# A change to a kernel

A Trainium2 kernel in raw Bass. Each change is traced through the code before it is run; then its result is given, and at the end why.

## The inputs

From the reference program:

~~~python
D_MODEL = 1024
BATCH = 1
SEQ = 256
DEPTH = 2
GRID_W = 64
CTX_LEN = 256
N_MIXERS = 2
N_SUB = 3
D_FF = 2816
MACARON_W = 0.5
NORM_EPS = 1e-6
GDN_DK = 128
GDN_DV = 128
GDN_HEADS = D_MODEL // GDN_DV
GDN_CONV = 5
GDN_CHUNK = 64
GDN_IN = 4 * D_MODEL + 4 * GDN_HEADS
DIFF_HD = 64
DIFF_VD = 2 * DIFF_HD
DIFF_HEADS = D_MODEL // DIFF_VD
DIFF_IN = 3 * D_MODEL
Q_BLOCK = 128
ROPE_BASE = 10000.0
N_GDN = (DEPTH + 1) // 2
N_DIFF = DEPTH // 2
kernel_name = 'hybrid_gdn_diffattn_macaron_dit'
F32 = jnp.float32
_drawn_inputs = setup_inputs
def setup_inputs(seed: int = 0) -> dict:
    key = jax.random.key(seed)
    ks = jax.random.split(key, 24)
    nrm = jax.random.normal
    D = D_MODEL
    dt = jnp.exp(jax.random.uniform(ks[12], (N_GDN, 2, GDN_HEADS), F32, math.log(1e-3), math.log(1e-1)))
    return {
        'x': nrm(ks[0], (BATCH, SEQ, D), F32),
        'c': nrm(ks[1], (BATCH, D), F32),
        'ctx': nrm(ks[2], (BATCH, CTX_LEN, D), F32),
        'c_ctx': nrm(ks[3], (D,), F32),
        'w_mod': nrm(ks[4], (DEPTH, D, N_SUB * 3 * D), F32) * (0.5 * D ** -0.5),
        'b_mod': nrm(ks[5], (DEPTH, N_SUB * 3 * D), F32) * 0.02,
        'norm_pre': 1.0 + 0.02 * nrm(ks[6], (DEPTH, N_SUB, D), F32),
        'norm_post': 1.0 + 0.02 * nrm(ks[7], (DEPTH, N_SUB, D), F32),
        'ffn_w_in': nrm(ks[8], (DEPTH, 2, D, 2 * D_FF), F32) * D ** -0.5,
        'ffn_w_out': nrm(ks[9], (DEPTH, 2, D_FF, D), F32) * D_FF ** -0.5,
        'gdn_w_in': nrm(ks[10], (N_GDN, D, GDN_IN), F32) * D ** -0.5,
        'gdn_conv': nrm(ks[11], (N_GDN, GDN_CONV, 3 * D), F32) * GDN_CONV ** -0.5,
        'gdn_A_log': jnp.log(jax.random.uniform(ks[13], (N_GDN, 2, GDN_HEADS), F32, 1.0, 16.0)),
        'gdn_dt_bias': dt + jnp.log(-jnp.expm1(-dt)),
        'gdn_o_gain': 1.0 + 0.02 * nrm(ks[14], (N_GDN, GDN_DV), F32),
        'gdn_w_out': nrm(ks[15], (N_GDN, D, D), F32) * D ** -0.5,
        'diff_w_in': nrm(ks[16], (N_DIFF, D, DIFF_IN), F32) * D ** -0.5,
        'diff_lambda': nrm(ks[17], (N_DIFF, 4, DIFF_HD), F32) * 0.1,
        'diff_subln': 1.0 + 0.02 * nrm(ks[18], (N_DIFF, DIFF_VD), F32),
        'diff_w_out': nrm(ks[19], (N_DIFF, D, D), F32) * D ** -0.5,
    }
def setup_inputs(seed=0):
    import zlib
    import numpy as np
    out = dict(_drawn_inputs(seed))
    spreads = {}
    factors = {'norm_pre': 4.066,
     'norm_post': 5.508,
     'gdn_o_gain': 8.0,
     'diff_lambda': 5.719,
     'diff_subln': 8.0}
    for name, (base, spread) in spreads.items():
        noise = np.random.default_rng([zlib.crc32(name.encode()), seed]).standard_normal(out[name].shape)
        drawn = base * np.exp(spread * noise) if base else spread * noise
        out[name] = __import__('jax').numpy.asarray(drawn.astype(out[name].dtype))
    for name, factor in factors.items():
        out[name] = (out[name] * factor).astype(out[name].dtype)
    return out
~~~

## The kernel

This version passes the check below. Parts that the changes do not touch are left out, as marked.

~~~python
import math
from contextlib import ExitStack, contextmanager
import numpy as np
import concourse.bass as bass
from concourse import mybir
F32 = mybir.dt.float32
ALU = mybir.AluOpType
ACT = mybir.ActivationFunctionType
AX_X = mybir.AxisListType.X
ds = bass.ds
P = 128
D = 1024
KC = D // P
LAT = 256
CTX = 256
TOK = CTX + LAT
DFF = 2816
FC = DFF // P
# ... lines 19 to 21 left out
TAPS = 5
# ... lines 23 to 25 left out
NC = TOK // P
EPS = 1e-6
# ... lines 28 to 33 left out
SLOTS = 4
UNIT = FC * P
MSLOTS = 4
MVEC = DEPTH * NSUB * 3
ROWS = {"norms": 96, "conv": 3 * KC * TAPS, "b_mod0": 72, "b_mod1": 72, "cond": 18}
# ... lines 39 to 41 left out
FAST = [0, 2, 3]
AHEAD = 4
N_SUMS = 7
MOD_FIRST = 2
# ... lines 46 to 51 left out
def post_event(n, v):
    return 2 * n + (1 - v) if n < 4 else n + 4
def pre_event(n, v):
    return 2 * n + (1 - v) if n < 5 else 10
# ... lines 56 to 84 left out
    at, places = 0, {}
# ... lines 86 to 89 left out
class Steps:
# ... lines 91 to 99 left out
    def loop(self, count, stride):
        with self.eng.Fori(0, count) as i:
            before = self.n
            self.i, self.stride = i, stride
            yield i
# ... lines 105 to 111 stand in the diff
 prod1_done prod2_done prod3_done prod4_done prod5_done prod6_done prod7_done
 p1_copied u2_copied u4_copied gate1_done gate2_done
 c11_added c21_added c22_added act1_done act2_done sums_made w_sums_made
 out_squared ssq_added post_sum post_rooted post_recip post_root y_scaled
 x_squared x_summed pre_sum pre_rooted pre_recip pre_root h_scaled h_ready
# ... lines 117 to 122 left out
 first_turned first_copied p1_done p1_masked y_done y_updated t_turned t_copied
 v_turned v_scaled k_turned k_copied
 ks_done r_done w_done vs_done vo_done s_done s_updated o_done o_scaled o_turned
# ... lines 126 to 132 stand in the diff
                    diff_w_in, diff_lambda, diff_subln, diff_w_out, consts, out):
    places, n_const = constant_places()
    unit0, group0 = [], []
# ... lines 136 to 142 left out
    with ExitStack() as ctx:
        def sb(name, shape):
            return ctx.enter_context(nc.sbuf_tensor(name, shape, F32))
        S = {name: ctx.enter_context(nc.semaphore(name)) for name in SEMAPHORES}
        w_landed = [ctx.enter_context(nc.semaphore(f"w_landed{i}")) for i in range(SLOTS)]
        m_landed = [ctx.enter_context(nc.semaphore(f"m_landed{i}")) for i in range(MSLOTS)]
        bank = ctx.enter_context(nc.psum_tensor("bank", [P, 8, 512], F32))
        cst = sb("cst", [P, n_const])
        xs = sb("xs", [P, KC, TOK])
        hs = sb("hs", [P, KC, TOK])
# ... lines 153 to 161 left out
        rt = sb("rt", [P, 8])
        lamv = sb("lamv", [P, 8])
# ... lines 164 to 167 left out
        eps_col = sb("eps_col", [P, 4])
# ... lines 169 to 184 left out
        ident, ones = k_("ident"), k_("ones")
        flat_big = big[:, :, :].rearrange("p a b -> p (a b)")
# ... lines 187 to 270 left out
        rows_of = [slice(0, HALF), slice(HALF, P)]
        def half_of(t, i):
            return slice(t * P + i * HALF, t * P + (i + 1) * HALF)
        def packed_half(t):
            return slice(t * HALF, (t + 1) * HALF)
# ... lines 276 to 278 left out
            for i in range(1, HEADS + 3):
                one_round(head(i), head(i - 1), head(i - 2), head(i - 3))
        def in_blocks(a):
# ... lines 282 to 288 stand in the diff
        conv_col = prm[:, names.index("conv"), :]
        cond_col = prm[:, names.index("cond"), :]
        side = [slice(CTX, TOK), slice(0, CTX)]
        block = ctx.enter_context(nc.Block())
        def slot(s, k, width):
            return ring[:, s % SLOTS, 0:k * width].rearrange("p (k n) -> p k n", k=k)
# ... lines 295 to 298 left out
        a11, a12 = even(hs[:, :, 0:CTX]), odd(hs[:, :, 0:CTX])
        a21, a22 = even(hs[:, :, CTX:TOK]), odd(hs[:, :, CTX:TOK])
# ... lines 301 to 305 left out
        def _(sp):
            sp.dma_start(cst[:, 0:2 * P], consts[:, 0:2 * P]).then_inc(S["consts_landed"], 16)
# ... lines 308 to 315 left out
                (rows_in[16:17, 4, :], gdn_o_gain),
                (rows_in[17:18, 4, :], diff_subln),
            ]
# ... lines 319 to 331 stand in the diff
                             ).then_inc(w_landed[s % SLOTS], 16)
            for n, (kind, l, j) in enumerate(SUBS):
                u = unit0[n]
                if kind == "ffn":
                    w_in, w_out = ffn_w_in[l, j // 2], ffn_w_out[l, j // 2]
                    with sp.Fori(0, FC // 4) as it:
# ... lines 338 to 349 left out
                else:
                    w_in, w_out = (gdn_w_in[0], gdn_w_out[0]) if kind == "gdn" else (diff_w_in[0], diff_w_out[0])
                    parts = [0, D, 2 * D, 3 * D] if kind == "gdn" else [D, 0, 2 * D]
                    uo = u
                    for i, at in enumerate(parts):
# ... lines 355 to 357 left out
                        if kind == "gdn" and i == 0:
                            sp.wait_ge(S["m_summed"], len(MOD_SUMMED[0]))
                            sp.dma_start(cst[:, 2 * P:], consts[:, 2 * P:]).then_inc(S["consts_landed"], 16)
                            load(w_in, uo, uo, KC, 4 * HEADS, 4 * D)
# ... lines 362 to 370 stand in the diff
                with pool.Fori(0, 9) as v:
                    for k in range(KC):
                        pool.wait_ge(S["mod_taken"], l * 9 * KC + v * KC + k + 1)
                        pool.dma_start(mring[:, k % MSLOTS, :], w_mod[l, k * P:(k + 1) * P, ds(v * D, D)]
                                       ).then_inc(m_landed[k % MSLOTS], 16)
# ... lines 376 to 412 left out
            pool.wait_ge(S["consts_landed"], 32)
# ... lines 414 to 423 left out
        def _(pe):
            mm = nc.tensor.matmul
            turn = nc.tensor.transpose
            pe.wait_ge(S["consts_landed"], 16)
# ... lines 428 to 441 stand in the diff
                    pe.wait_ge(S["m_rows_copied"], i + 1)
                for q in range(4):
                    last = mm(bank[32 * q:32 * q + 2, 4, 0:256], cond[:, k, :],
                              mring[:, k % MSLOTS, q * 256:(q + 1) * 256], start=(k == 0), stop=(k == KC - 1))
                last.then_inc(S["mod_taken"], 1)
            def mod_sum(i):
# ... lines 448 to 450 left out
                pe.wait_ge(S["mod_taken"], (i + 1) * KC + MSLOTS)
# ... lines 452 to 456 left out
            def mod_turn(i):
                pe.wait_ge(S["m_rows_copied"], i + 2)
                turn(bank[:, 5, 0:P], mrow[:, 0:P], ident)
                turn(bank[:, 5, P:2 * P], mrow[:, P:2 * P], ident).then_inc(S["m_turned"], 1)
            def unit_wait(unit, s):
                s %= SLOTS
                pe.wait_ge(w_landed[s], (unit - s) * (16 // SLOTS) + 16)
            def group(g, r, w, rhs, cols=TOK, rows=P, starts=False, ready=None):
                pe.wait_ge(S["acc_freed"], g + 1)
                n_k = w.shape[1]
                for k in range(n_k):
# ... lines 468 to 470 left out
                    if k == 0 and starts:
                        last.then_inc(S["unit_started"], 1)
                last.then_inc(S["acc_done"], 1)
            def post_sum(e):
                pe.wait_ge(S["out_squared"], e * KC + KC)
                pe.wait_ge(S["ssq_added"], (e + 1) * (KC - 1))
                pe.wait_ge(S["x_updated"], KC + 4 * e)
                at = (e % 2) * LAT if e < 8 else LAT
                for t in range(2):
                    last = mm(bank[:, 6, t:t + 1], ssq[:, at + t * P:at + (t + 1) * P], ones[:, 0:1], start=True, stop=True)
                last.then_inc(S["post_sum"], 1)
            def pre_sum(p):
                pe.wait_ge(S["x_summed"], (p + 1) * 3)
                pe.wait_ge(S["h_scaled"], p * 4)
                for t in range(2):
                    for a in range(2):
                        last = mm(bank[:, 7, t:t + 1], ssx[:, a, t * P:(t + 1) * P], ones[:, 0:1], start=(a == 0), stop=(a == 1))
                last.then_inc(S["pre_sum"], 1)
            def post_spread(e):
                pe.wait_ge(S["post_recip"], e + 1)
                for t in range(2):
                    last = mm(bank[:, 6, LAT + t * P:LAT + (t + 1) * P], rt[:, 2 + t:3 + t].to_broadcast([P, P]), ident,
                              start=True, stop=True)
                last.then_inc(S["post_root"], 1)
            def pre_spread(p):
                pe.wait_ge(S["pre_recip"], p + 1)
                for t in range(2):
                    last = mm(bank[:, 7, LAT + t * P:LAT + (t + 1) * P], rt[:, 6 + t:7 + t].to_broadcast([P, P]), ident,
                              start=True, stop=True)
# ... lines 500 to 513 stand in the diff
                    for k in range(4):
                        mod_unit(i, 4 * half + k)
                def first_four():
                    e = post_event(n - 1, 0)
                    p = pre_event(n, 0)
                    def half(q, cols, v):
                        g = g0 + q
                        w = slot(u0 + q // 2, KC, 256)[:, :, (q % 2) * P:(q % 2 + 1) * P]
                        for k in range(KC):
                            if q == 0:
                                pe.wait_ge(S["h_ready"], pre_event(n, v) * KC + k + 1)
                            last = mm(bank[:, g % 4, cols], w[:, k, :], hs[:, k, cols], start=(k == 0), stop=(k == KC - 1),
                                      skip_group_check=True)
                            if k == 0 and (v, q) in ((1, 0), (0, 2)):
                                last.then_inc(S["unit_started"], 1)
# ... lines 529 to 533 left out
                    for q in range(4):
                        if q % 2 == 0:
                            unit_wait(u0 + q // 2, u0 + q // 2)
                        pe.wait_ge(S["acc_freed"], g0 + q + 1)
# ... lines 538 to 541 left out
                    for q in range(4):
                        half(q, side[0], 0).then_inc(S["acc_done"], 1)
                if n in FAST:
# ... lines 545 to 556 left out
                    def ahead_p1(j):
                        if j % 2 == 0:
                            unit_wait(u0 + j, u0 + j)
                        pe.wait_ge(S["acc_freed"], g0 + j + 1)
                        b11 = weights(u0 + j // 2 * 2)[0]
                        product(j, b11, j % 2, a11, True, first="unit_started" if j == 0 else None,
                                need=(lambda k: pe.wait_ge(S["h_ready"], pre_event(n, 1) * KC + 2 * k + 1)) if j == 0 else None
                                ).then_inc(S["prod1_done"], 1)
                    def ahead_p2(j, between=None):
                        pe.wait_ge(S["p1_copied"], before + j + 1)
                        if j == 0:
                            pe.wait_ge(S["h_ready"], (pre_event(n, 1) + 1) * KC)
# ... lines 569 to 639 left out
                    uo, go = u0 + FC, g0
                    def out_group(at, q, v, cols):
                        g = go + at * KC + q
                        r = at * 4 + q
                        if at:
                            starts, unit = q > 0, uo + r
                        else:
                            starts, unit = q < 5, uo + q
                        unit_wait(unit, unit)
                        pe.wait_ge(S["acc_freed"], g + 1)
                        if at == 0 and q == 0:
                            pe.wait_ge(S["act1_done"], before + FC - 1)
                        if at == 0 and q == 3:
                            pe.wait_ge(S["c21_added"], before + FC)
                        if at == 1 and q == 0:
                            pe.wait_ge(S["act2_done"], before + FC)
                        w = slot(unit, FC, P)
                        for k in range(FC):
                            if at == 0 and q == 0 and k == FC - 1:
                                pe.wait_ge(S["act1_done"], before + FC)
                            last = mm(bank[:, g % 4, 0:LAT], w[:, k, :], big[:, k, cols], start=(k == 0), stop=(k == FC - 1))
                            if k == 0 and starts:
                                last.then_inc(S["unit_started"], 1)
                        last.then_inc(S["acc_done"], 1)
                if n == 5:
# ... lines 665 to 686 left out
                    uo, go = u0 + FC, g0 + 2 * FC
                    def out_group(at, q, v, cols):
                        g = go + q
                        unit = uo + q
                        unit_wait(unit, unit)
                        pe.wait_ge(S["acc_freed"], g + 1)
                        w = slot(unit, FC, P)
                        for k in range(FC):
                            if q == 0 and k >= FC - 2:
                                pe.wait_ge(S["acc_freed"], go + 2 * (k - (FC - 2)) + 2)
                            last = mm(bank[:, g % 4, 0:LAT], w[:, k, :], big[:, k, cols], start=(k == 0), stop=(k == FC - 1))
                            if k == 0:
                                last.then_inc(S["unit_started"], 1)
                        last.then_inc(S["acc_done"], 1)
                if kind != "ffn":
                    first_four()
                if kind == "gdn":
# ... lines 704 to 774 left out
                    def first_turns(g):
                        for d in range(2):
# ... lines 777 to 779 left out
                            src = yy[g % 2][:, 0, :] if d == 0 else tt_[:, 1, :]
# ... lines 781 to 914 left out
                    uo, go = u0 + 17, g0 + 33
                    def out_group(at, q, v, cols):
                        r = q // 2
                        unit_wait(uo + r, uo + r)
                        group(go + at * KC + q, go + q, slot(uo + r, KC, 256)[:, :, (q % 2) * P:(q % 2 + 1) * P],
                              lambda k: big[:, 2 * KC + k, cols], cols=LAT,
                              starts=(q == 0) if at == 0 else (q % 2 == 0 and q > 0))
                if kind == "diff":
# ... lines 923 to 942 left out
                    for r in range(4):
                        ux = u0 + 8 + r
                        unit_wait(ux, ux)
                        for t in range(NC):
                            g = g0 + 16 + 4 * r + t
                            pe.wait_ge(S["acc_freed"], g + 1)
                            for k in range(KC):
                                last = mm(bank[:, g % 4, 0:256], hs[:, k, t * P:(t + 1) * P], slot(ux, KC, 256)[:, k, :],
                                          start=(k == 0), stop=(k == KC - 1))
                                if k == 0 and t == 0:
                                    last.then_inc(S["unit_started"], 1)
# ... lines 954 to 988 left out
                    pe.wait_ge(S["acc_freed"], g0 + 32 + 4)
# ... lines 990 to 1000 left out
                    uo, go = u0 + 12, g0 + 32
                    def out_group(at, q, v, cols):
                        r = q // 2
                        unit_wait(uo + r, uo + r)
                        group(go + q, go + q, slot(uo + r, KC, 256)[:, :, (q % 2) * P:(q % 2 + 1) * P],
                              lambda k: big[:, 3 * KC + k, 0:LAT], cols=LAT, starts=(q % 2 == 0))
                if n < 4:
                    e, p = post_event(n, 1), pre_event(n + 1, 1)
                    chain = {0: lambda: post_sum(e), 1: lambda: post_spread(e), 4: lambda: pre_sum(p), 5: lambda: pre_spread(p)}
                    def mods(s):
                        for u, i in enumerate(MOD_SUMMED.get(n, [])):
                            if SUM_AHEAD_OF[u] == s:
                                mod_sum(i)
                            if TURN_AHEAD_OF[u] == s:
                                mod_turn(i)
                    for q in range(KC):
                        mods(q)
                        out_group(0, q, 1, side[1])
                    for q in range(KC):
                        mods(KC + q)
# ... lines 1021 to 1042 stand in the diff
            steps = Steps(act, S["act_steps"])
            def inv_root(dst, src, eps, scale):
                steps.link(fn(dst, src, ACT.Ln, bias=eps, scale=scale))
                return fn(dst, dst, ACT.Exp, scale=-0.5)
            act.wait_ge(S["params_ready"], len(ROWS))
            fn(cond[:, :, :].rearrange("p k v -> p v k"),
               cond_col[:, 0:16].rearrange("p (v k) -> p v k", v=2), ACT.Silu).then_inc(S["cond_ready"], 1)
            def post_rooted(e):
                act.wait_ge(S["post_sum"], e + 1)
# ... lines 1052 to 1058 stand in the diff
                       ).then_inc(S["x_squared"], 1)
            def pre_rooted(p):
                act.wait_ge(S["pre_sum"], p + 1)
                fn(rt[:, 4:6], bank[:, 7, 0:2], ACT.Sqrt, bias=eps_col[:, 0:1], scale=1.0 / D).then_inc(S["pre_rooted"], 1)
            def affine(n, v, ks):
                p, m = pre_event(n, v), SUBS[n][1] * 9 + SUBS[n][2] * 3
                act.wait_ge(S["m_ready"], m + 2)
                act.wait_ge(S["scales_ready"], 2 * n + 1)
                for k in ks:
                    act.wait_ge(S["h_scaled"], p * 4 + k // 2 + 1)
                    fn(hs[:, k, side[v]], hs[:, k, side[v]], ACT.Identity, bias=modv[:, m, v, k:k + 1],
                       scale=pre_scale[:, n, v, k:k + 1]).then_inc(S["h_ready"], 1)
            def copy_p1(n, j):
                act.wait_ge(S["prod1_done"], FAST.index(n) * FC + j + 1)
                fn(p1c[j], bank[:, (group0[n] + j) % 4, 0:LAT], ACT.Copy).then_inc(S["p1_copied"], 1)
# ... lines 1074 to 1080 left out
            for n, (kind, l, j) in enumerate(SUBS):
                g0 = group0[n]
                if n in FAST:
# ... lines 1084 to 1087 left out
                    def copy_u4(j, c):
                        act.wait_ge(S["prod5_done"], before + j + 1)
                        fn(u4c[c % 2], x_bank(c), ACT.Copy).then_inc(S["u4_copied"], 1)
# ... lines 1091 to 1093 left out
                    def pair(j, c, short=False):
                        if not short or c:
                            copy_u4(j - 1, c + 3)
                        if not short:
                            act.wait_ge(S["prod1_done"], before + j + 1)
                            fn(p1c[c], x_bank(c), ACT.Copy).then_inc(S["p1_copied"], 1)
# ... lines 1100 to 1107 left out
                        fn(u2c[c % 2], x_bank(c), ACT.Copy).then_inc(S["u2_copied"], 1)
# ... lines 1109 to 1124 left out
                    go = g0
                if n == 5:
                    width, jj0 = LAT, 0
                    def gates(i, r):
                        for jj in range(2):
                            act.wait_ge(S["acc_done"], g0 + i * 4 + jj + 1)
                            act.wait_ge(S["acc_freed"], g0 + i * 4 + 2 * jj + 2)
# ... lines 1132 to 1135 left out
                    go = g0 + 2 * FC
                if kind == "gdn":
                    def conv_chunk(i, q):
                        g = g0 + i * KC + q + (1 if i else 0)
                        act.wait_ge(S["acc_done"], g + 1)
                        fn(conv_in[:, q % 2, :, PAD:PAD + LAT], bank[:, g % 4, :].rearrange("p (s t) -> p s t", s=2),
                           ACT.Copy).then_inc(S["acc_freed"], 1)
# ... lines 1143 to 1257 left out
                    go = g0 + 33
                if kind == "diff":
# ... lines 1260 to 1267 left out
                    for r in range(4):
                        for t in range(NC):
                            g = g0 + 16 + 4 * r + t
                            act.wait_ge(S["acc_done"], g + 1)
                            fn(v_rows[:, t, r * 256:(r + 1) * 256], bank[:, g % 4, 0:256], ACT.Copy).then_inc(S["acc_freed"], 1)
                    nc.scalar.preload_act_table_set("natural_log_exp_and_others")
                    act.wait_ge(S["lam_exp"], 1)
                    fn(lamv[:, 2:4], lamv[:, 0:2], ACT.Exp).then_inc(S["lam_exp"], 1)
# ... lines 1276 to 1283 left out
                    def copy_a(h, ts):
                        for t in ts:
# ... lines 1286 to 1288 left out
                            fn(at_[:, :, t * P:(t + 1) * P], bank[:, 2 + t, :].rearrange("p (k q) -> p k q", k=NC),
                               ACT.Copy).then_inc(S["a_copied"], 1)
# ... lines 1291 to 1296 left out
                    def root(h):
                        of("attn_sum", h, 1, 1)
                        inv_root(rat[h % 2], bank[:, h % 2, LAT:2 * LAT], eps_col[:, 0:1], 1.0 / P).then_inc(S["attn_root"], 1)
# ... lines 1300 to 1313 left out
                    go = g0 + 32
                def evacuate(at, q, v):
# ... lines 1316 to 1322 left out
                    fn(hs[:, chunk, side[v]], bank[:, g % 4, 0:LAT], ACT.Copy, scale=post_scale[:, n, v, chunk:chunk + 1]
                       ).then_inc(S["acc_freed"], 1)
# ... lines 1325 to 1341 left out
                if n < 5:
# ... lines 1343 to 1351 left out
                        pre_rooted(p)
                        nc.scalar.preload_act_table(ACT.Silu)
                    else:
# ... lines 1355 to 1369 stand in the diff
            steps.did(v_.memset(one_of_two[:, 1:2], 1.0))
# ... lines 1371 to 1382 stand in the diff
                else:
                    dve.wait_ge(S["mod_taken"], i * KC + (MSLOTS + KC))
                v_.tensor_copy(mrow[:, :], bank[:, 4, 0:256]).then_inc(S["m_rows_copied"], 1)
            def mod_steps(n, first, count):
                some = MOD_SUMMED[n]
                for at in range(first, first + count):
# ... lines 1389 to 1391 left out
                    if i > some[0] and k == 2:
                        mod_rows(i - 1)
# ... lines 1394 to 1398 left out
                    dve.wait_ge(m_landed[k % MSLOTS], i * (KC * 16 // MSLOTS) + (k // MSLOTS + 1) * 16)
                    if k == 0 and SUMMED.index(i) > 1:
                        dve.wait_ge(S["m_summed"], SUMMED.index(i) - 1)
                    for v in range(2):
# ... lines 1403 to 1405 left out
                        else:
                            if v == 0:
                                dve.wait_ge(S["m_scaled"], SUMMED.index(i) * KC + k)
                            else:
                                dve.wait_ge(S["mod_taken"], i * KC + MSLOTS + k)
                            last = v_.scalar_tensor_tensor(acc[:, v, :], w, cond[:, k, v:v + 1], acc[:, v, :], ALU.mult, ALU.add)
                        last.then_inc(S["mod_taken" if v else "m_scaled"], 1)
            def mod_columns(i, l):
                dve.wait_ge(S["m_turned"], i + 1)
                turned = bank[:, 5, 0:256].rearrange("p (t q v) -> p v q t", t=2, q=4)[:, 0:2]
                bias = b_mod_col[l][:, ds((i - l * 9) * KC, KC)].rearrange("p (q t) -> p q t", t=2)
                for v in range(2):
                    last = v_.tensor_tensor(modv[:, ds(i, 1), v, :].rearrange("p o (q t) -> p (o q) t", t=2),
                                            turned[:, v], bias, ALU.add)
                last.then_inc(S["m_ready"], 1)
# ... lines 1421 to 1434 left out
            def post_recip(e):
                dve.wait_ge(S["post_rooted"], e + 1)
                v_.reciprocal(rt[:, 2:4], rt[:, 0:2]).then_inc(S["post_recip"], 1)
            def update(e, v):
                dve.wait_ge(S["post_root"], e + 1)
                r = bank[:, 6, LAT:TOK].unsqueeze(1).to_broadcast([P, 2, LAT])
                for jx in range(5):
# ... lines 1442 to 1444 left out
                    if jx:
                        y = hs[:, 2 * jx - 2:2 * jx, side[v]]
                        x_ = xs[:, 2 * jx - 2:2 * jx, side[v]]
                        dve.wait_ge(S["y_scaled"], e * 4 + jx)
                        v_.tensor_tensor(x_, x_, y, ALU.add).then_inc(S["x_updated"], 1)
            def x_sums(p, js):
                for jx in js:
                    dve.wait_ge(S["x_squared"], p * 4 + jx + 1)
                    if jx > 1:
                        dve.wait_ge(S["x_summed"], p * 3 + jx - 1)
                    v_.tensor_tensor(ssx, ssx, xsq[jx % 2], ALU.add).then_inc(S["x_summed"], 1)
            def pre_recip(p):
                dve.wait_ge(S["pre_rooted"], p + 1)
                v_.reciprocal(rt[:, 6:8], rt[:, 4:6]).then_inc(S["pre_recip"], 1)
            def h_scale(p, v):
                dve.wait_ge(S["pre_root"], p + 1)
                r = bank[:, 7, LAT:TOK].unsqueeze(1).to_broadcast([P, 2, LAT])
                for jx in range(4):
                    v_.tensor_tensor(hs[:, 2 * jx:2 * jx + 2, side[v]], xs[:, 2 * jx:2 * jx + 2, side[v]], r, ALU.mult
                                     ).then_inc(S["h_scaled"], 1)
            def weight_sum(fast, half, unit, t):
# ... lines 1466 to 1468 left out
                for v in range(2):
                    s = (u + 2 * half + v) % SLOTS
                    dve.wait_ge(w_landed[s], (u + unit + (v - s)) * (16 // SLOTS) + 16)
# ... lines 1472 to 1482 left out
            def rows_sums(n):
                done, made = (pre_event(n, 0)) * KC, FAST.index(n) * N_SUMS
                for part, ks in enumerate((slice(0, 2), slice(2, 4))):
                    dve.wait_ge(S["h_ready"], done + 4 * part + 4)
                    v_.tensor_tensor(s1[:, ks], a21[:, ks], a22[:, ks], ALU.add).then_inc(S["sums_made"], 1)
# ... lines 1488 to 1491 left out
                    else:
                        dve.wait_ge(S["sums_made"], made + 4)
                        v_.tensor_tensor(s2[:, ks], s1[:, ks], a11[:, ks], ALU.subtract).then_inc(S["sums_made"], 1)
# ... lines 1495 to 1508 stand in the diff
                if n in FAST:
                    fast = FAST.index(n)
# ... lines 1511 to 1516 left out
                    def add_c22(j, c):
                        dve.wait_ge(S["u4_copied"], before + j + 1)
                        dve.wait_ge(S["prod7_done"], before + j + 1)
                        v_.tensor_tensor(u4c[c % 2], u4c[c % 2], bank[:, (g0 + 3) % 4, 0:LAT], ALU.add).then_inc(S["c22_added"], 1)
# ... lines 1521 to 1525 left out
                    def add_c21(j, c):
                        dve.wait_ge(S["prod4_done"], before + j + 1)
                        v_.tensor_tensor(u2c[c % 2], u2c[c % 2], bank[:, (g0 + 3) % 4, 0:LAT], ALU.add).then_inc(S["c21_added"], 1)
# ... lines 1529 to 1533 left out
                    def pair(j, c, short=False, sums=True, mod=None):
# ... lines 1535 to 1548 left out
                        if not short:
                            dve.wait_ge(S["p1_copied"], before + j + 1)
                            dve.wait_ge(S["prod2_done"], before + j + 1)
                            v_.tensor_tensor(c11[c], p1c[c], bank[:, (g0 + 2) % 4, 0:LAT], ALU.add).then_inc(S["c11_added"], 1)
# ... lines 1553 to 1572 left out
                    go = g0
                if n == 5:
                    def products(i):
                        for jj in range(2):
                            dve.wait_ge(S["acc_done"], g0 + i * 4 + jj + 3)
                            dve.wait_ge(S["silu_done"], i * 2 + jj + 1)
                            v_.tensor_tensor(big[:, ds(i * 2 + jj, 1), 0:LAT], bank[:, (g0 + 2 + jj) % 4, 0:LAT].unsqueeze(1),
                                             sg[:, jj, 0:LAT].unsqueeze(1), ALU.mult).then_inc(S["acc_freed"], 2)
                    with dve.Fori(0, FC // 2) as i:
                        products(i)
                    go = g0 + 2 * FC
                if kind == "gdn":
                    v_.memset(convp, 0.0).then_inc(S["pads_zeroed"], 1)
                    def conv_chunk(i, q):
                        dve.wait_ge(S["acc_freed"], g0 + 4 + i * KC + q + (2 if i else 1))
# ... lines 1588 to 1684 left out
                    def place_base(n, h):
                        for d in range(2):
                            if d == 0 and h is not None:
                                of("w_done", h, 2 * NC, 2 * NC - 1)
                            dst = yy[n % 2][:, 0, :] if d == 0 else tt_[:, 1, :]
# ... lines 1690 to 1780 left out
                    go = g0 + 33
                if kind == "diff":
                    def rotary(i):
                        x = big[:, KC + i, CTX:TOK] if i < KC else big[:, i - KC, 0:LAT]
                        dve.wait_ge(S["acc_freed"], g0 + i + 1 + 4)
# ... lines 1786 to 1788 left out
                        v_.tensor_tensor(x, rtmp[i % 2], rtmp2[i % 2], ALU.add).then_inc(S["rotated"], 1)
# ... lines 1790 to 1793 left out
                    v_.tensor_reduce(lamv[:, 0:2], lam_prod[:, :, :], axis=AX_X, op=ALU.add).then_inc(S["lam_exp"], 1)
# ... lines 1795 to 1808 left out
                    def mix(h):
                        st, pr = stat[h % 2], probs[h % 2]
                        for t in range(2):
# ... lines 1812 to 1817 left out
                            v_.scalar_tensor_tensor(amix[:, t, :], pr[:, 2 * t + 1, :], st[:, 16 + t:17 + t], amix[:, t, :],
                                                    ALU.mult, ALU.add).then_inc(S["mixed_done"], 1)
# ... lines 1820 to 1822 left out
                    go = g0 + 32
                if kind != "ffn":
                    dve.wait_ge(S["head_closed"], HEADS + 1 if kind == "gdn" else 2 * HEADS + 2)
                def add_square(q, v):
                    e = post_event(n, v)
                    dve.wait_ge(S["out_squared"], e * KC + q + 1)
                    if q > 1:
                        dve.wait_ge(S["ssq_added"], e * (KC - 1) + q - 1)
                    v_.tensor_tensor(ssq[:, side[v]], ssq[:, side[v]], sq[:, q % 2, side[v]], ALU.add
                                     ).then_inc(S["ssq_added"], 1)
# ... lines 1833 to 1839 left out
                if n < 4:
# ... lines 1841 to 1843 left out
                    for q in range(1, KC):
                        add_square(q, 1)
# ... lines 1846 to 1850 left out
                    post_recip(e)
                    for q in range(1, KC):
                        add_square(q, 0)
                        if q in chain:
                            chain[q]()
# ... lines 1856 to 1864 stand in the diff
                        weight_sum(FAST.index(n + 1), 0, 0, t)
                post_recip(e)
                between(0)
                update(e, 0)
                if n < 5:
                    p = pre_event(n + 1, 0)
                    x_sums(p, (1, 2, 3))
                    between(1)
                    pre_recip(p)
                    between(2)
                    h_scale(p, 0)
# ... lines 1876 to 1897 left out
~~~

## The check

Each version is built for the chip and then run in the instruction-level simulator with its race detector on. The run must end, and the outputs must be finite and agree with the reference within bounds. A version can fail by a data race, a semaphore race, a deadlock, NaN or inf, wrong values, a read of memory that it has not written, or a refusal by the build. The simulator fills memory that was never written with NaN and refuses most reads of bytes that still belong to an earlier tile.

## Change 1, to the kernel above

~~~diff
--- before.py
+++ after.py
@@ -105,7 +105,7 @@
             assert self.n - before == stride, (self.n - before, stride)
         self.i, self.n = None, before + count * stride
 SEMAPHORES = """
- consts_landed rows_landed x_landed lam_landed unit_started mod_taken
+ consts_landed rows_landed ctx_landed x_landed lam_landed unit_started mod_taken
  rows_turned params_ready x_turned x_updated cond_ready banks_set pads_zeroed
  m_rows_copied m_turned m_ready m_scaled m_summed
  acc_done acc_freed silu_done scales_ready
@@ -126,7 +126,7 @@
  lam_exp
  turned_back rotated scores_done max_done probs_done mixed_done a_turned a_copied
  attn_done attn_squared attn_sum attn_root
- y_turned y_copied out_landed
+ xy_turned xy_copied y_out_ready out_landed
 """.split()
 def hybrid_backbone(nc, x, c, ctx_in, c_ctx, w_mod, b_mod, norm_pre, norm_post, ffn_w_in, ffn_w_out,
                     gdn_w_in, gdn_conv, gdn_A_log, gdn_dt_bias, gdn_o_gain, gdn_w_out,
@@ -282,7 +282,8 @@
             return a.rearrange("p (t k i) -> p t k i", t=NC, k=P // BASE)
         rows_in = flat_big[:, 0:len(ROWS) * P].rearrange("p (a b) -> p a b", a=len(ROWS))
         x_in = flat_big[:, 1024:1024 + NC * D].rearrange("p (t d) -> p t d", t=NC)
-        y_out = flat_big[:, 0:2 * D].rearrange("p (t d) -> p t d", t=2)
+        x_rows = flat_big[:, FC * TOK:FC * TOK + 2 * D].rearrange("p (t d) -> p t d", t=2)
+        y_rows = flat_big[:, FC * TOK + 2 * D:FC * TOK + 4 * D].rearrange("p (t d) -> p t d", t=2)
         names = list(ROWS)
         b_mod_col = [prm[:, names.index(f"b_mod{l}"), :] for l in range(DEPTH)]
         norms_col = prm[:, names.index("norms"), :]
@@ -319,13 +320,14 @@
             assert len(small) == N_SMALL
             for dst, src in small:
                 sp.dma_start(dst, src).then_inc(S["rows_landed"], 16)
-            sp.dma_start(x_in[:, 0:2, :], ctx_in[0].rearrange("(t p) d -> p t d", p=P)).then_inc(S["x_landed"], 16)
+            sp.dma_start(x_in[:, 0:2, :], ctx_in[0].rearrange("(t p) d -> p t d", p=P)).then_inc(S["ctx_landed"], 16)
             sp.dma_start(x_in[:, 2:4, :], x[0].rearrange("(t p) d -> p t d", p=P)).then_inc(S["x_landed"], 16)
             for dst, src in ((alog[:, :], gdn_A_log), (dtb[:, :], gdn_dt_bias)):
                 sp.dma_start(dst, src.rearrange("o d h -> o (d h)").to_broadcast([P, 2 * HEADS])
                              ).then_inc(S["lam_landed"], 16)
             sp.dma_start(lam_row[:, :], diff_lambda.rearrange("o a b -> o (a b)").to_broadcast([P, 4 * HALF])
                          ).then_inc(S["lam_landed"], 16)
+            sp.wait_ge(S["mod_taken"], MSLOTS + 4)
             def load(w, unit, s, k, width, at, rows=P):
                 sp.wait_ge(S["unit_started"], unit + 1)
                 sp.dma_start(slot(s, k, width), w[:, ds(at, width)].rearrange("(k p) n -> p k n", p=rows)
@@ -362,9 +364,10 @@
                             uo += 1
                     for r in range(4):
                         load(w_out, uo + r, uo + r, KC, 256, r * 256)
-            sp.wait_ge(S["y_copied"], KC)
-            sp.dma_start(out[0].rearrange("(t p) d -> p t d", p=P), y_out).then_inc(S["out_landed"], 16)
-            sp.wait_ge(S["out_landed"], 16)
+            for t in range(2):
+                sp.wait_ge(S["y_out_ready"], t + 1)
+                sp.dma_start(out[0, t * P:(t + 1) * P, :], x_rows[:, t, :]).then_inc(S["out_landed"], 16)
+            sp.wait_ge(S["out_landed"], 32)
         @block.gpsimd
         def _(pool):
             def mod_loads(l):
@@ -428,14 +431,6 @@
             pe.wait_ge(S["rows_landed"], N_SMALL * 16)
             for b, rows in enumerate(ROWS.values()):
                 turn(bank[:, b, 0:rows], rows_in[0:rows, b, :], ident[0:rows, 0:rows]).then_inc(S["rows_turned"], 1)
-            pe.wait_ge(S["x_landed"], 32)
-            for k in range(KC):
-                b = (5 + k) % 8
-                if k >= 3:
-                    pe.wait_ge(S["params_ready"], k - 2)
-                for t in range(NC):
-                    last = turn(bank[:, b, t * P:(t + 1) * P], x_in[:, t, k * P:(k + 1) * P], ident)
-                last.then_inc(S["x_turned"], 1)
             def mod_unit(i, k):
                 pe.wait_ge(m_landed[k % MSLOTS], i * (KC * 16 // MSLOTS) + (k // MSLOTS + 1) * 16)
                 if k == 0:
@@ -500,14 +495,35 @@
                 last.then_inc(S["pre_root"], 1)
             def nothing():
                 pass
+            def turn_x(v, jx):
+                b = (6, 7, 0, 1, 2, 3, 6, 7)[4 * (1 - v) + jx]
+                if jx == 0:
+                    pe.wait_ge(S["ctx_landed" if v else "x_landed"], 16)
+                if v == 0 and jx > 1:
+                    pe.wait_ge(S["x_updated"], jx - 1)
+                for a in range(2):
+                    for t in range(2):
+                        last = turn(bank[:, b, a * LAT + t * P:a * LAT + (t + 1) * P],
+                                    x_in[:, 2 * (1 - v) + t, (2 * jx + a) * P:(2 * jx + a + 1) * P], ident)
+                last.then_inc(S["x_turned"], 1)
             pe.wait_ge(S["cond_ready"], 1)
-            pe.wait_ge(S["x_updated"], KC)
-            between_mods = {1: lambda: pre_sum(0), 2: lambda: pre_spread(0), 5: lambda: pre_sum(1), 6: lambda: pre_spread(1)}
-            for i in range(MOD_FIRST):
-                for k in range(KC):
-                    mod_unit(i, k)
-                    between_mods.get(i * KC + k, nothing)()
-                mod_turn(i)
+            for k in range(MSLOTS):
+                mod_unit(0, k)
+            for v in (1, 0):
+                for jx in range(4):
+                    turn_x(v, jx)
+            mod_unit(0, 4)
+            pre_sum(0)
+            mod_unit(0, 5)
+            mod_unit(0, 6)
+            pre_spread(0)
+            mod_unit(0, 7)
+            pre_sum(1)
+            between_mods = {0: lambda: mod_turn(0), 1: lambda: pre_spread(1)}
+            for k in range(KC):
+                mod_unit(1, k)
+                between_mods.get(k, nothing)()
+            mod_turn(1)
             for n, (kind, l, j) in enumerate(SUBS):
                 u0, g0 = unit0[n], group0[n]
                 def mod_four(i, half):
@@ -1021,22 +1037,33 @@
                         out_group(1, q, 0, side[0])
                         chain.get(q, nothing)()
                     mods(2 * KC)
-                else:
+                elif n == 4:
                     for q in range(KC):
-                        out_group(0, q, 0, slice(0, LAT) if n > 4 else side[0])
+                        out_group(0, q, 0, side[0])
                     e = post_event(n, 0)
                     post_sum(e)
                     post_spread(e)
-                    if n == 4:
-                        pre_sum(pre_event(5, 0))
-                        pre_spread(pre_event(5, 0))
-            for k in range(KC):
-                pe.wait_ge(S["x_updated"], KC + 4 * 9 + k // 2 + 1)
-                if k >= 4:
-                    pe.wait_ge(S["y_copied"], k - 3)
-                for t in range(2):
-                    last = turn(bank[:, k % 4, t * P:(t + 1) * P], xs[:, k, CTX + t * P:CTX + (t + 1) * P], ident)
-                last.then_inc(S["y_turned"], 1)
+                    pre_sum(pre_event(5, 0))
+                    pre_spread(pre_event(5, 0))
+                else:
+                    def turn_row(src, at, k):
+                        for t in range(2):
+                            last = turn(bank[:, at, t * P:(t + 1) * P],
+                                        src[:, k, CTX + t * P:CTX + (t + 1) * P], ident)
+                        last.then_inc(S["xy_turned"], 1)
+                    pe.wait_ge(S["x_updated"], KC + 4 * 9)
+                    for q in range(KC):
+                        out_group(0, q, 0, slice(0, LAT))
+                        if q:
+                            pe.wait_ge(S["xy_copied"], 2 * q - 1)
+                        turn_row(xs, 4, q)
+                        if q:
+                            pe.wait_ge(S["acc_freed"], go + q + 4)
+                            turn_row(hs, 5, q - 1)
+                    post_sum(post_event(n, 0))
+                    pe.wait_ge(S["acc_freed"], go + KC + 4)
+                    pe.wait_ge(S["xy_copied"], 2 * KC - 1)
+                    turn_row(hs, 5, KC - 1)
         @block.scalar
         def _(act):
             fn = nc.scalar.activation
@@ -1052,7 +1079,7 @@
                 fn(rt[:, 0:2], bank[:, 6, 0:2], ACT.Sqrt, bias=eps_col[:, 0:1], scale=1.0 / D).then_inc(S["post_rooted"], 1)
             def x_squares(p, v, js):
                 for jx in js:
-                    act.wait_ge(S["x_updated"], 2 * jx + 2 if p < 2 else KC + 4 * (p - 2) + jx + 1)
+                    act.wait_ge(S["x_updated"], 4 * p + jx + 1)
                     if jx == 3:
                         act.wait_ge(S["x_summed"], p * 3 + 1)
                     fn(ssx if jx == 0 else xsq[jx % 2], xs[:, 2 * jx:2 * jx + 2, side[v]], ACT.Square
@@ -1355,15 +1382,11 @@
                         x_squares(p, 0, range(4))
                         pre_rooted(p)
                     affine(n + 1, 0, range(KC))
-            for k in range(KC):
-                act.wait_ge(S["y_turned"], k + 1)
-                fn(y_out[:, :, k * P:(k + 1) * P], bank[:, k % 4, 0:2 * P].rearrange("p (t f) -> p t f", t=2),
-                   ACT.Copy).then_inc(S["y_copied"], 1)
         @block.vector
         def _(dve):
             v_ = nc.vector
             steps = Steps(dve, S["dve_steps"])
-            v_.memset(eps_col[:, 0:1], EPS).then_inc(S["unit_started"], SLOTS - 1)
+            v_.memset(eps_col[:, 0:1], EPS).then_inc(S["unit_started"], SLOTS - 2)
             v_.memset(eps_col[:, 1:2], EPS * P).then_inc(S["mod_taken"], MSLOTS)
             steps.did(v_.memset(eps_col[:, 2:3], 1.0))
             steps.link(v_.memset(one_of_two[:, :], 0.0))
@@ -1371,12 +1394,14 @@
             for b, rows in enumerate(ROWS.values()):
                 dve.wait_ge(S["rows_turned"], b + 1)
                 v_.tensor_copy(prm[:, b, 0:rows], bank[:, b, 0:rows]).then_inc(S["params_ready"], 1)
-            for k in range(KC):
-                dve.wait_ge(S["x_turned"], k + 1)
-                v_.tensor_copy(xs[:, k, :], bank[:, (5 + k) % 8, :]).then_inc(S["x_updated"], 1)
-            dve.wait_ge(S["x_updated"], KC)
+            dve.wait_ge(S["params_ready"], len(ROWS))
             v_.memset(bank[:, 4, 0:256], 0.0).then_inc(S["m_rows_copied"], 1)
-            v_.memset(lamv[:, 7:8], 0.0).then_inc(S["acc_freed"], 4)
+            def copy_x(v):
+                for jx in range(4):
+                    dve.wait_ge(S["x_turned"], 4 * (1 - v) + jx + 1)
+                    v_.tensor_copy(xs[:, 2 * jx:2 * jx + 2, side[v]],
+                                   bank[:, (6, 7, 0, 1, 2, 3, 6, 7)[4 * (1 - v) + jx], :].rearrange("p (a t) -> p a t", a=2)
+                                   ).then_inc(S["x_updated"], 1)
             def mod_rows(i):
                 if i in SUMMED:
                     dve.wait_ge(S["m_summed"], SUMMED.index(i) + 1)
@@ -1495,14 +1520,23 @@
                         v_.tensor_tensor(s3[:, ks], a11[:, ks], a21[:, ks], ALU.subtract).then_inc(S["sums_made"], 1)
                 dve.wait_ge(S["sums_made"], made + 5)
                 v_.tensor_tensor(s4, a12, s2, ALU.subtract).then_inc(S["sums_made"], 1)
-            for v in (1, 0):
-                p = pre_event(0, v)
-                x_sums(p, (1, 2, 3))
-                pre_recip(p)
-                h_scale(p, v)
-            for i in range(MOD_FIRST):
-                mod_rows(i)
-                mod_columns(i, 0)
+            p = pre_event(0, 1)
+            copy_x(1)
+            x_sums(p, (1, 2, 3))
+            copy_x(0)
+            dve.wait_ge(S["x_updated"], KC)
+            v_.memset(lamv[:, 7:8], 0.0).then_inc(S["acc_freed"], 4)
+            pre_recip(p)
+            h_scale(p, 1)
+            p = pre_event(0, 0)
+            x_sums(p, (1, 2, 3))
+            mod_rows(0)
+            pre_recip(p)
+            mod_columns(0, 0)
+            h_scale(p, 0)
+            v_.memset(lamv[:, 7:8], 0.0).then_inc(S["unit_started"], 1)
+            mod_rows(1)
+            mod_columns(1, 0)
             scales_pre(0)
             for n, (kind, l, j) in enumerate(SUBS):
                 g0 = group0[n]
@@ -1856,9 +1890,30 @@
                         if n in FAST:
                             mod_steps(n, at, STEPS_LAT[q])
                             at += STEPS_LAT[q]
-                else:
+                elif n == 4:
                     for q in range(1, KC):
                         add_square(q, 0)
+                else:
+                    def copy_row(dst, at, k, done):
+                        dve.wait_ge(S["xy_turned"], done)
+                        v_.tensor_copy(dst[:, :, k * P:(k + 1) * P],
+                                       bank[:, at, 0:LAT].rearrange("p (t f) -> p t f", t=2)
+                                       ).then_inc(S["xy_copied"], 1)
+                    for q in range(KC):
+                        if q:
+                            add_square(q, 0)
+                        copy_row(x_rows, 4, q, 2 * q if q else 1)
+                        if q:
+                            copy_row(y_rows, 5, q - 1, 2 * q + 1)
+                    e = post_event(n, 0)
+                    copy_row(y_rows, 5, KC - 1, 2 * KC)
+                    post_recip(e)
+                    dve.wait_ge(S["post_recip"], e + 1)
+                    dve.wait_ge(S["xy_copied"], 2 * KC)
+                    for t in range(2):
+                        v_.scalar_tensor_tensor(x_rows[:, t, :], y_rows[:, t, :], rt[:, 2 + t:3 + t], x_rows[:, t, :],
+                                                ALU.mult, ALU.add).then_inc(S["y_out_ready"], 1)
+                    continue
                 e = post_event(n, 0)
                 def between(t):
                     if n + 1 in FAST:
~~~

### Trace

1. Hunks in order.
 - Semaphore list: adds ctx_landed, xy_turned, xy_copied, y_out_ready; drops y_turned, y_copied.
 - Views: y_out is replaced by x_rows and y_rows in `flat_big`, from FC*TOK.
 - Sync queue: the ctx load counts on ctx_landed. A wait `mod_taken >= MSLOTS + 4` comes before the weight loads. The output leaves as two DMAs gated by y_out_ready.
 - Tensor engine, start: the eight x turns over banks (5+k)%8 go. `turn_x` uses banks 6,7,0,1 for v=1 and 2,3,6,7 for v=0. The opening is interleaved with mod units (bank 4), `pre_sum`/`pre_spread` (bank 7) and `mod_turn` (bank 5).
 - Tensor engine, end: n=5 turns xs into bank 4 and hs into bank 5.
 - Scalar: the x_squares threshold becomes 4p+jx+1; the final copies go.
 - Vector: unit_started is seeded 2, then 1 later. `copy_x` replaces the x copies, the acc_freed memset moves, the opening is reordered, and n=5 ends with `copy_row` and the fused combine.

2. Sync queue: can `sp.wait_ge(S["mod_taken"], MSLOTS + 4)` be met? The Vector memset gives 4, and `mod_unit(0, 0..3)` gives one each through `last.then_inc(S["mod_taken"], 1)`, making 8. Those units need mring loads gated at mod_taken 1 to 4, plus cond_ready and the bank 4 memset (`m_rows_copied` 1). None of these needs the weight loads, so no cycle appears.

3. The ctx/latent split: `turn_x(1, jx)` waits ctx_landed 16 and reads x_in tiles 0 and 1. `turn_x(0, jx)` waits x_landed 16 and reads tiles 2 and 3. Each semaphore now carries one DMA, so 16 means all of it. `copy_x(v)` writes side[v], where side[1] is 0:CTX. The halves match.

4. Banks 0 to 3 in `turn_x`: are the parameter turns still there? The Tensor engine waits cond_ready first. Scalar raises it after params_ready >= len(ROWS) = 5, so every bank 0 to 4 copy has completed. Banks 6 and 7 are reused by v=0, jx=2 and 3. The waits `x_updated >= jx-1` give 1 (bank 6, v=1 jx=0 copied) and 2 (bank 7, v=1 jx=1 copied). Those reuses are ordered.

5. Bank 7 after that. `turn_x(0, 3)` leaves latent chunks 6 and 7 in all 512 columns of bank 7. Its reader is Vector's fourth copy in `copy_x(0)`, which takes x_updated to 8. The next Tensor write to bank 7 is `pre_sum(0)`: `mm(bank[:, 7, t:t + 1], ssx..., start=(a == 0), ...)`, columns 0 and 1. Question: is that write held until the copy is done?

6. The Tensor stream between them: `turn_x(0,3)`, `mod_unit(0, 4)`, `pre_sum(0)`. The unit waits m_landed[0] for its second load; k is not 0, so there is no m_rows_copied wait. `pre_sum(0)` waits `x_summed >= 3` and `h_scaled >= 0`, the latter already true. Neither names x_updated.

7. Does x_summed 3 imply the copy? Vector's order is `copy_x(1)`, `x_sums(p, (1, 2, 3))`, `copy_x(0)`, then `dve.wait_ge(S["x_updated"], KC)`. The third x_summed increment comes from the last addition of `x_sums`, issued before any of the four latent copies. So x_summed = 3 is reached with x_updated possibly 4, and says nothing about 8.

8. Does m_landed[0] imply it indirectly? The Pool load for k=4 waits `mod_taken >= 0 + 0 + 4 + 1` = 5, which is the seed 4 plus `mod_unit(0, 0)`. That unit precedes all the x turns on the Tensor queue, so no path runs through Vector's latent copies. The wait for KC sits on the Vector queue after the copy and does not hold the Tensor engine.

9. The removed code did close this: the old Tensor stream had `pe.wait_ge(S["x_updated"], KC)` after cond_ready and before any `pre_sum`. The new stream has no replacement. The matmul writes bank 7 columns 0 and 1 across the partitions while the Vector copy reads columns 0:512 of the same bank, unordered. The Trainium skill's PSUM page says a Tensor write and a Vector read on one bank and quadrant must be kept apart by a semaphore, or the reads return wrong data. Here the very bytes overlap too: if the sum lands first, two tokens of latent chunk 6 become sums of squares. Once x_summed is 3, Vector still has up to four copies to do, so the overlap is not a remote possibility; a late m_landed only moves the time and adds no order.

10. Other uses of bank 7: `pre_rooted(0)` on Scalar reads columns 0:2 after pre_sum and inherits the gap. `pre_spread(0)` waits pre_recip 1, which Vector issues after its KC wait, so it is ordered. `pre_sum(1)` waits h_scaled 4, so it is ordered behind the reads of bank 7 by the first `h_scale`.

11. Deadlock in the opening: Vector's `mod_rows(0)` needs mod_taken 12, reached by `mod_unit(0,7)`, which follows `pre_spread(0)`; that needs pre_recip(0), which is before it on Vector. `mod_columns(0, 0)` needs `mod_turn(0)`, run after `mod_unit(1,0)`, which needs m_rows_copied 2 from `mod_rows(0)`. `h_scale(p=1)` needs `pre_spread(1)`, after `mod_unit(1,1)`. No loop. Scalar's opening order is in left-out lines.

12. unit_started: 2 then 1 makes 3 as before. The first Tensor start in n=0 needs h_ready, which needs scales_ready from `scales_pre(0)`, issued on Vector after the memset that adds 1. The x_squares threshold 4p+jx+1 equals KC+4(p-2)+jx+1 for p >= 2.

13. The end: xy_turned runs x0=1, x1=2, y0=3, x2=4, y1=5, up to y7=16. `copy_row` waits 1, then 2q and 2q+1, and 16: they match. The reuse wait `xy_copied >= 2q-1` at q=2 is 3, meaning x1 and y0 copied, so banks 4 and 5 are free. hs reads wait acc_freed go+q+4, the evacuation of chunk q-1. x_rows and y_rows span 11264 to 15360, above the 22 rows of `big` this FFN reads; n=4 indexes row 31 of `big`, so the span fits a 512-wide `big`. x plus y times the per-token reciprocal is the old update. The combine's operands are all SBUF.

14. Weighing: the tail, the counters and the split appear sound. The missing order between `pre_sum(0)`'s write of bank 7 and Vector's read in `copy_x(0)` at jx=3 holds on every schedule and is met in the opening, before any wrong value could reach the output comparison. The race detector is expected to report it first.

Verdict before the run: it fails with a data race (chance of passing: 4 in 100).

### Result

The version failed with a data race.

~~~text
PsumBankConflict: PSUM bank conflict (core 0): PE WRITE(bank) and the earlier DVE READ(bank) both use PSUM bank 7, partitions 0-31, and nothing orders them: the earlier instruction is DVE instruction #22 and engine PE is only synchronized with DVE instructions through #18.
Prior Instruction I-9532 : DVE TensorCopy wait:S[x_turned]>=8 out=[dt.float32@xs_set+3328:[[4096, 128], [512, 2], [1, 256]]] in=[dt.float32@bank_set+3584:[[4096, 128], [1, 512]]]  update:S[x_updated]++1
Current Instruction I-953 :  PE Matmult wait:S[h_scaled]>=0 out=[dt.float32@bank_set+3584:[[4096, 128], [1, 1]]] in=[dt.float32@cst_set+128:[[2944, 128], [1, 1]], dt.float32@room_set+2560:[[7464, 128], [1, 128]]] start_tensor_calc=True stop_tensor_calc=False tile_size=(128, 128) tile_position=(0, 0) 
~~~

## Trying a fix

Step 9 found it. The message's DVE instruction #22 is `copy_x(0)`'s copy waiting `x_turned` 8. PE, synchronized through #18 by `x_summed` 3, writes bank 7 in `pre_sum(0)`. The removed wait for `x_updated` KC must return, now just before `pre_sum(0)`, after all turns.

~~~diff
--- before.py
+++ after.py
@@ -514,4 +514,5 @@
                     turn_x(v, jx)
             mod_unit(0, 4)
+            pe.wait_ge(S["x_updated"], KC)
             pre_sum(0)
             mod_unit(0, 5)
~~~

`x_updated` reaches KC only after all four latent copies, so bank 7 is free before `pre_sum(0)` writes it. The copies need only turns already queued and the context sums, not `pre_sum(0)`, so no cycle arises. Later increments come from Vector after the counted ones, so the count is safe. The other opening banks and the tail's counts hold in the printed code; what remains is a second fault resting on left-out Scalar lines. Chance of passing: 88 in 100.

The patched version passed the check.

The run confirms that the restored wait clears the reported conflict and that no second fault stops the check; the patched version was not run on a chip. The patch cures the fault, since the Tensor write now follows the last bank 7 copy. It gives up the overlap of `pre_sum(0)` with the latent copies. Moving `x_sums(p, (1, 2, 3))` below `copy_x(0)` on Vector is another place to mend, untried.

## Why change 1 failed

By the Trainium skill's PSUM page, a Tensor write and a Vector read of one bank and quadrant need a semaphore between them. Before the change, `pe.wait_ge(S["x_updated"], KC)` ahead of the opening sums protected these lines. On a chip such a collision raises an error and mostly returns wrong read data, and here the bytes overlap too. Harm is possible whenever the two meet; not run.

The trace in hindsight. Steps 5 to 9 decided it, naming the exact pair and the missing wait, and they hold.

Step 11 left Scalar's opening order to left-out lines, and step 12 rested partly on the unseen body of `scales_pre`. The patched version keeps those parts and the whole tail of step 13, so in the simulator the doubts about deadlock, the `unit_started` seeds and the row turns are settled. The trace named no independent second fault; step 10's gap for `pre_rooted(0)` follows from the same missing order and closes with the same wait.

To carry over. When a broad wait is removed, find for each PSUM bank that it covered which increment proves the last reader done before the next Tensor write. A semaphore raised by the same engine before that reader was issued proves nothing about it.
